# A change to a kernel

A Trainium2 kernel in raw Bass. Each change is traced through the code before it is run; then its result is given, and at the end why.

## The inputs

From the reference program:

~~~python
D_MODEL = 1024
BATCH = 1
SEQ = 512
DEPTH = 1
ATTN_WIDTH = 512
N_HEADS = 8
HEAD_DIM = 64
N_KV_GROUPS = 2
HEADS_PER_GROUP = N_HEADS // N_KV_GROUPS
KV_WIDTH = N_KV_GROUPS * HEAD_DIM
CMP_LEN = 32
CMP_STRIDE = 16
CMP_HIDDEN = 256
SEL_BLOCK = 64
SEL_TOPN = 16
WINDOW = 512
Q_BLOCK = 64
N_BRANCH = 3
ROPE_THETA = 10000.0
SSM_WIDTH = D_MODEL - ATTN_WIDTH
SSM_GROUP = 16
SSM_GROUPS = SSM_WIDTH // SSM_GROUP
SSM_STATE = 64
SSM_CHUNK = 128
DT_MIN = 1e-3
DT_MAX = 1e-1
EPS = 1e-6
IN_WIDTH = ATTN_WIDTH + 6 * KV_WIDTH + ATTN_WIDTH + N_BRANCH * N_HEADS + 2 * SSM_WIDTH
DEPTH_2 = 2
GRID_W = 64
NA_HEADS = 8
NA_HEAD_DIM = 64
NA_WIDTH = NA_HEADS * NA_HEAD_DIM
NA_WIN_R = 8
NA_WIN_C = 16
DA_HEADS = 4
DA_HEAD_DIM = 64
DA_V_DIM = 2 * DA_HEAD_DIM
DA_WIDTH = DA_HEADS * DA_V_DIM
MIX_WIDTH = NA_WIDTH + DA_WIDTH
IN_COLS = 4 * NA_WIDTH + 4 * DA_WIDTH
Q_BLOCK_2 = 128
T5_BUCKETS = 32
T5_MAX_EXACT = 8
T5_MAX_DIST = 128
NORM_EPS = 1e-6
SUBLN_EPS = 1e-5
def setup_inputs(seed=0):
    out = dict(first_inputs(seed))
    for name, value in second_inputs(seed + 1).items():
        if name != "x":
            out[name + "_2"] = value
    return out
def setup_inputs(seed=0):
    import zlib
    import numpy as np
    out = dict(_drawn_inputs(seed))
    spreads = {}
    factors = {'b_ada': 8.0,
     'norm_g': 8.0,
     'q_norm_g': 8.0,
     'k_cmp_norm_g': 8.0,
     'k_slc_norm_g': 8.0,
     'k_win_norm_g': 8.0,
     'cmp_pos_k': 8.0,
     'cmp_pos_v': 5.947,
     'cmp_w1_k': 3.843,
     'cmp_w2_k': 3.819,
     'ssm_a_re': 64.0,
     'ssm_a_im': 51.968,
     'ssm_log_dt': 64.0,
     'ssm_b_re': 64.0,
     'ssm_b_im': 64.0,
     'ssm_c_re': 64.0,
     'ssm_c_im': 60.88,
     'glu_b': 8.0,
     'norm_g_2': 6.3,
     'na_rpb_2': 7.061,
     'lambda_q2_2': 3.301,
     'subln_g_2': 8.0,
     'final_g_2': 28.415}
    for name, (base, spread) in spreads.items():
        noise = np.random.default_rng([zlib.crc32(name.encode()), seed]).standard_normal(out[name].shape)
        drawn = base * np.exp(spread * noise) if base else spread * noise
        out[name] = __import__('jax').numpy.asarray(drawn.astype(out[name].dtype))
    for name, factor in factors.items():
        out[name] = (out[name] * factor).astype(out[name].dtype)
    return out
~~~

## The kernel

This version passes the check below. Parts that the changes do not touch are left out, as marked.

~~~python
import math
from contextlib import ExitStack
import numpy as np
import concourse.bass as bass
from concourse import mybir
T = 512
D = 1024
P = 128
NT = T // P
KD = D // P
AW = 512
NH, HD, NG = 8, 64, 2
CL, CS, NCMP = 32, 16, 32
SG, SC, SN = 32, 16, 64
GP = SG // 2
LC = 8
NCH = T // LC
NAH, DAH, DAV = 8, 4, 128
GRID, GROWS = 64, 8
KCOL = [0, 8, 24, 32]
KW = 32 * GROWS
# ... lines 22 to 28 stand in the diff
SCALE = HD ** -0.5
GELU_A, GELU_B = math.sqrt(2.0 / math.pi), 0.044715
COLS = {}
ROWS = {}
CONS = {}
def _lay(table, names):
    at = 0
    for name, n in names:
        table[name] = (at, at + n)
        at += n
    return at
N_COLS = _lay(COLS, [("a_re", GP), ("a_im", GP), ("log_dt", GP), ("c", KD), ("norm_g", KD), ("b_ada", 2 * KD),
                     ("pos_k", 16), ("pos_v", 16), ("ssm_d", 4), ("glu_b", 4),
                     ("b_re", GP * SC), ("b_im", GP * SC), ("c_re", GP * SC), ("c_im", GP * SC),
# ... lines 43 to 49 stand in the diff
    fp32r = mybir.dt.float32r
    ALU = mybir.AluOpType
    ACT = mybir.ActivationFunctionType
    AX = mybir.AxisListType
    ADD, SUB, MUL, MAX, MIN = ALU.add, ALU.subtract, ALU.mult, ALU.max, ALU.min
    ctx = ExitStack()
    with ctx:
        def sb(name, n, parts=P):
            return ctx.enter_context(nc.sbuf_tensor(name, [parts, n], fp32))
        def sb2(name, n, dtype=fp32):
            return second.enter_context(nc.sbuf_tensor(name, [P, n], dtype))
        def sem(name):
            return ctx.enter_context(nc.semaphore(name))
        def cut(view, **dims):
            return view.rearrange("p (" + " ".join(dims) + ") -> p " + " ".join(dims), **dims)
# ... lines 65 to 71 stand in the diff
        small = sb("small", 640)
        ones_row = sb("ones_row", P)[0:1, :]
        with ExitStack() as first:
            sb1 = lambda name, n: first.enter_context(nc.sbuf_tensor(name, [P, n], fp32))
            hT_t = sb1("hT_t", KD * T)
            gate_b = sb1("gate_b", D)
            pw = sb1("pw", 5 * GP * (LC + 1))
            bb = sb1("bb", 3 * GP * SC)
# ... lines 80 to 91 stand in the diff
        y2 = cut(sb2("y2", NT * D)[:, :], i=NT, f=D)
        prob2 = cut(ring[:, 0:SLOT], b=8, t=T)
# ... lines 94 to 100 stand in the diff
        def col(name):
            return cols[:, COLS[name][0]:COLS[name][1]]
        def row(name):
            return rows[:, ROWS[name][0]:ROWS[name][1]]
        def con(name):
            return cons[:, CONS[name][0]:CONS[name][1]]
        x = cut(x_t[:, :], i=NT, f=D)
        hT = cut(hT_t[:, :], k=KD, t=T)
# ... lines 109 to 112 left out
        ident = con("ident")
# ... lines 114 to 140 left out
        qTr = cut(tmp_b[:, 0:2048], h=4, t=T)
# ... lines 142 to 147 left out
        mod_row = soft[0:1, 0:2 * D]
        hid_tok = soft[0:66, 0:512]
        u_again = cut(x_t[:, 0:2048], f=4, t=T)
        r8 = soft[:, 4 * T:4 * T + GP * NCH]
        qr = soft[:, 4 * T:5 * T]
        qtmp = soft[:, 5 * T:6 * T]
        ang = tmp_b[:, 0:1184]
# ... lines 155 to 161 stand in the diff
            sm_at[0] += n
            assert sm_at[0] <= 640
            return small[:, sm_at[0] - n:sm_at[0]]
        ss = stat(48)
        ssq = stat(16)
# ... lines 167 to 169 left out
        modA = stat(KD)
        modS = stat(KD)
# ... lines 172 to 184 left out
        k_dup = cut(bb[:, 0:512], b=2, g=NG, u=2, d=HD)
        hid, hid_t = pw[:, 0:256], pw[:, 256:512]
        spent = cols[:, COLS["b_re"][0]:COLS["c_im"][1]]
# ... lines 188 to 194 stand in the diff
            "y_out", "y_back", "x_back", "q_stats", "q_rstd", "q_ready", "q_T", "q_evac", "za_tanh", "y_pre", "y_tanh", "y_gelu",
            "glu_done", "glu_tanh", "ssm_ready", "cs_done", "cs_ready", "cs_exp", "cp_ready", "cp_T", "cp_evac", "co_done", "co_used",
            "gate_tanh", "scores_done", "scores_taken", "exp_done", "mixed", "pT_done", "pT_evac", "o_done", "o_used",
            "mix_ready", "mixT_done", "mixT_evac", "wo_done", "x_ready", "w_hi_ready", "w_split", "xT_lo", "mixT_lo", "mixT_moved", "gain_in", "yb_ready", "lam_dot", "lam_exp", "lam_ready", "g_tanh", "g_ready",
            "o_stats", "o_rstd", "n_stats", "n_rstd", "out_ready", "out_sent", "vec_step", "act_step", "pool_step", "bada_in")}
        arrive = [sem(f"weights_in_{k}") for k in range(SLOTS)]
        bias_in = [sem(f"bias_in_{k}") for k in range(2)]
# ... lines 202 to 225 left out
        UNITS_NA = [(i, h) for h in range(NAH) for i in range(NT)]
        UNITS_DA = [(i, h) for h in range(DAH) for i in range(NT)]
        U_DA = [len(UNITS1) + l * (len(UNITS_NA) + len(UNITS_DA)) for l in range(LAYERS)]
        U_NA = [u + len(UNITS_DA) for u in U_DA]
        ST_DA = [len(UNITS1) + l * (len(UNITS_NA) + 2 * len(UNITS_DA)) for l in range(LAYERS)]
        ST_NA = [s + 2 * len(UNITS_DA) for s in ST_DA]
# ... lines 232 to 241 left out
        KINDS = ("v", "g", "q", "k")
        KIND_COL = {"q": 0, "k": 1, "v": 2, "g": 3}
        def half_chunk(n):
# ... lines 245 to 247 left out
            c0 = 2048 * (j < 8) + 512 * KIND_COL[KINDS[j // 2 % 4]]
            return wide(w2in[l], c0 + (j % 2) * HC, HC)
        def pt2(l, j):
            return PT_B2 + 32 * l + 2 * j
        FIRST = [(0, 0), (1, 0), (0, 1), (1, 1)] + [(j, a) for j in range(2, 8) for a in range(2)]
        SECOND = [(j, a) for j in range(8, 16) for a in range(2)]
# ... lines 254 to 259 left out
        LOADS = NAH + DAH
        def bias_load(l, half, h):
            return LOADS * l + (h if half else DAH + h)
# ... lines 263 to 266 left out
        S_BANKS = [6, 7, 2, 3]
        EARLY = 2
        MIX_AT = 2 * KD + 2
        ROW_BANKS = [(4, 5), (2, 3), (4, 5), (6, 7)]
        def mix_bank(m):
            return bank[4 + m] if m < 4 else bank[4 + m % 2]
# ... lines 273 to 299 left out
        def _(pool):
            steps = [0]
            def settle(ins):
                ins.then_inc(S["pool_step"], 1)
                steps[0] += 1
                pool.wait_ge(S["pool_step"], steps[0])
# ... lines 306 to 314 left out
            pool.wait_ge(S["xT_done"], 2 * NT)
            settle(pool.memset(x2[:, :, :, T - 1:T + 2 * CS], 0.0))
            pool.wait_ge(S["params_in"], 48)
            settle(pool.tensor_copy(x2[:, 0, 0, T:T + 2 * CS:2], col("pos_k")))
            pool.tensor_copy(x2[:, 1, 0, T:T + 2 * CS:2], col("pos_v")).then_inc(S["x2_zero"], 1)
            pool.wait_ge(S["proj_evac"], PT_U + 4)
# ... lines 321 to 343 left out
            pool.wait_ge(S["gate_done"], 2)
            for i in range(NT):
                pool.dma_start(x[:, i, :], io["x"].rearrange("(r c) f -> c r f", r=GROWS)[16 * i:16 * (i + 1)]).then_inc(S["x_back"], 16)
            def load_bias(n):
# ... lines 348 to 351 left out
                pool.dma_start(bias_ring[:, n % 2, 0:src.shape[-1]], src).then_inc(bias_in[n % 2], 16)
            def x_rstd(r, parts):
                sums = cut(ssq, c=4, i=NT)
                for a in range(2):
                    pair = slice(2 * a, 2 * a + 2)
                    pool.wait_ge(S["n_stats"], 2 * r + a + 1)
                    if parts == 4:
# ... lines 359 to 365 stand in the diff
                pool.dma_start(gain, io["gains"][l]).then_inc(S["gain_in"], 16)
                x_rstd(l, 4 if l else 2)
                if l == LAYERS:
                    break
                at_ = LOADS * l
# ... lines 371 to 377 left out
        def _(act):
            steps = [0]
            def settle(ins):
                ins.then_inc(S["act_step"], 1)
                steps[0] += 1
                act.wait_ge(S["act_step"], steps[0])
# ... lines 384 to 389 stand in the diff
            act.activation(glu_hb, col("glu_b"), ACT.Copy, scale=0.5).then_inc(S["act_step"], 1)
            steps[0] += 1
            act.wait_ge(S["x_in"], 16 * NT)
# ... lines 393 to 396 left out
            ins.then_inc(S["x_stats"], 1)
            act.wait_ge(S["zr_ready"], 1)
            act.activation(th, zr, ACT.Tanh, scale=0.5).then_inc(S["em_ready"], 1)
            act.wait_ge(S["lam_dot"], 1)
            act.activation(lam_t, lam_t, ACT.Exp).then_inc(S["lam_exp"], 1)
            for i in range(NT):
                for b in range(2):
                    act.wait_ge(S["xT_done"], 2 * i + b + 1)
                    act.activation(hT[:, 4 * b:4 * b + 4, i * P:(i + 1) * P], cut(bank[6 + b][:, :], k=4, t=P), ACT.Copy)\
                        .then_inc(S["xT_evac"], 1)
            for c in range(4):
# ... lines 408 to 411 left out
                act.wait_ge(S["ada_done"], c + 1)
                act.activation(mod_row[:, c * 512:(c + 1) * 512], bank[c][0:1, :], ACT.Copy).then_inc(S["mod_row"], 1)
# ... lines 414 to 421 stand in the diff
            for f in range(4):
                src = proj(PT_U + f)[:, :].rearrange("p (n s) -> p s n", s=LC)
                act.activation(cut(uT[:, f * T:(f + 1) * T], s=LC, n=NCH), src, ACT.Copy).then_inc(S["proj_evac"], 1)
            act.wait_ge(S["x2_zero"], 1)
            for s in range(2):
# ... lines 427 to 430 left out
                ins.then_inc(S["proj_evac"], 1)
            for i in range(NT):
                src = proj(PT_KV + i)
                act.activation(kvs[:, i, :], src[:, 0:256], ACT.Copy).then_inc(S["proj_evac"], 1)
            act.wait_ge(S["cl_ready"], 1)
            for n in range(8):
                act.wait_ge(S["wt_done"], n + 1)
                dst = w_re if n < 4 else w_im
                act.activation(dst[:, (n % 4) * 512:(n % 4 + 1) * 512], bank[4 + n % 4][:, :], ACT.Copy).then_inc(S["wt_evac"], 1)
            for n in range(8):
# ... lines 441 to 443 left out
                act.activation(dst, cut(bank[4 + n % 4][0:SC, :], a=4, m=P), ACT.Copy).then_inc(S["kk_evac"], 1)
            for s in range(2):
                act.wait_ge(S["hid_done"], s + 1)
                act.activation(hid_tok[:, s * 256:(s + 1) * 256], bank[s][0:66, 0:256], ACT.Copy).then_inc(S["hid_evac"], 1)
            for i in range(NT):
# ... lines 449 to 451 left out
                act.activation(q_tok[:, i, :], src[:, :], ACT.Copy).then_inc(S["proj_evac"], 1)
            act.wait_ge(S["hid_ready"], 1)
            act.activation(hid_t, hid_t, ACT.Tanh, scale=GELU_A).then_inc(S["hid_tanh"], 1)
            for i in range(NT):
                src = proj(PT_KW + i)
                act.activation(kvw[:, i, :], src[:, 0:280], ACT.Copy).then_inc(S["proj_evac"], 1)
# ... lines 458 to 477 left out
            def move_q(i):
# ... lines 479 to 483 left out
                act.activation(kwT[:, :, tok], cut(bank[6][:, 256:512], g=NG, t=P), ACT.Copy).then_inc(S["q_evac"], 1)
# ... lines 485 to 493 left out
            act.activation(soft[:, 0:1024], soft[:, 0:1024], ACT.Exp, scale=SCALE).then_inc(S["cs_exp"], 1)
            act.wait_ge(S["gate_done"], 2)
            for c in range(2):
                act.activation(gate_b[:, c * 512:(c + 1) * 512], bank[6 + c][:, :], ACT.Copy).then_inc(S["gate_ready"], 1)
            for n in range(2):
                act.wait_ge(S["cp_T"], n + 1)
                act.activation(probT[:, n, :], bank[2 + n][:, :], ACT.Copy).then_inc(S["cp_evac"], 1)
            for f in range(4):
                act.wait_ge(S["glu_done"], f + 1)
                act.activation(cut(uT, f=4, t=T)[:, f, :], bank[4 + f][:, :], ACT.Tanh, scale=0.5,
                               bias=glu_hb[:, f:f + 1]).then_inc(S["glu_tanh"], 1)
# ... lines 505 to 509 left out
            def move_T(u, width):
# ... lines 511 to 514 left out
                act.activation(probT_of(u)[:, 0:width], bank[u % 2][:, 0:width], ACT.Copy).then_inc(S["pT_evac"], 1)
# ... lines 516 to 522 left out
            for f in range(4):
                act.wait_ge(S["mixT_done"], f + 1)
                act.activation(cut(hT[:, f, :], c=GRID, r=GROWS).rearrange("p c r -> p r c"),
# ... lines 526 to 532 stand in the diff
                    if n >= 2:
                        act.wait_ge(*half_used(n - 2))
                    ks = slice(0, KD) if k is None else slice(k, k + 1)
# ... lines 536 to 544 stand in the diff
                    act.activation(hT_hi[:, 4 * b:4 * b + 4, i * P:(i + 1) * P], cut(bank[ROW_BANKS[i][b]][:, :], k=4, t=P), ACT.Copy)\
                        .then_inc(S["xT_evac"], 1)
            def norm_stats(r, squares_of, n):
                for t in range(8):
                    squares_of(t)
                    if r and t in (1, 3):
                        split_hi(n - 2 + t // 2)
                    if t in (5, 7):
                        act.sem_inc(S["n_stats"], 1)
                    if t >= 6 and r < LAYERS:
                        split_hi(n + t - 6)
                        if t == 6:
                            rows_hi(r, 0)
                            rows_hi(r, 1)
                if r < LAYERS:
# ... lines 560 to 566 stand in the diff
                    per = 1 + half
                    u0, k0 = (U_DA if half else U_NA)[l], (ST_DA if half else ST_NA)[l]
                    for t, (j, a) in enumerate(FIRST if half else SECOND):
                        if t == 15:
                            for e in range(EARLY):
                                exp_step(k0 + e, T if half else KW)
                        kind, hb = KINDS[j // 2 % 4], j % 2
                        src = proj(pt2(l, 8 * (1 - half)) + t)
# ... lines 575 to 588 stand in the diff
                            act.activation(tanh2[:, toks, f], pair, ACT.Tanh, scale=0.5).then_inc(S["proj_evac"], 1)
                        if a and j % 8 < 7:
# ... lines 591 to 597 stand in the diff
                                exp_step(k0 + per * j + t, T if half else KW)
                        if LAG <= j < len(units) + LAG:
                            move_T(u0 + j - LAG, T if half else KW)
                        if half and j >= LAG_O:
# ... lines 602 to 604 left out
                            act.activation(o_all[:, i, h, :], bank[4 + (u0 + m) % 2][:, 0:DAV], ACT.Copy,
                                           scale=rinv_0[:, m % 8:m % 8 + 1]).then_inc(S["o_used"], 1)
# ... lines 607 to 619 stand in the diff
            def arrived(c):
                pe.wait_ge(arrive[c % SLOTS], landed(c))
            def freed(ins):
                ins.then_inc(S["w_free"], 1)
            def mm(out, lhsT, rhs, first, last):
                return pe.matmul(out, lhsT, rhs, start=first, stop=last)
            for i in range(NT):
                pe.wait_ge(S["params_in"], 48)
                pe.wait_ge(S["xn_ready"], i + 1)
                for b in range(2):
                    if i:
                        pe.wait_ge(S["xT_evac"], 2 * i + b - 1)
                    for k in range(4):
                        ins = pe.transpose(bank[6 + b][:, k * P:(k + 1) * P], xn[:, i % 2, (4 * b + k) * P:(4 * b + k + 1) * P], ident)
                    ins.then_inc(S["xT_done"], 1)
            def mod_columns(c):
                pe.wait_ge(S["mod_row"], c + 1)
# ... lines 637 to 639 left out
            pe.wait_ge(S["c_silu"], 1)
            for c in range(4):
# ... lines 642 to 645 left out
                ins.then_inc(S["ada_done"], 1)
                if c:
                    mod_columns(c - 1)
                pe.wait_ge(S["ada_done"], c + 1)
                pe.sem_inc(S["w_free"], 1)
            mod_columns(3).then_inc(S["mod_cols"], 1)
            def proj(p, lhsT, rhs, n, kt=KD):
# ... lines 653 to 658 stand in the diff
                proj(p, lambda k: w[:, k, f0:f0 + P], lambda k: hT[:, k, :], T)
            def proj_tok(p, w, i, f0, n):
                proj(p, lambda k: hT[:, k, i * P:(i + 1) * P], lambda k: w[:, k, f0:f0 + n], n)
# ... lines 662 to 668 stand in the diff
            used(PT_U + 4)
            arrived(CH_K)
# ... lines 671 to 706 left out
            pe.wait_ge(S["proj_evac"], PT_KV + 4)
# ... lines 708 to 715 left out
                pe.sem_inc(S["w_free"], 1)
# ... lines 717 to 781 left out
            pe.wait_ge(S["proj_evac"], PT_ZA + 4)
# ... lines 783 to 788 left out
            pe.wait_ge(S["csl_wide"], 1)
            pe.wait_ge(S["bada_in"], 16)
            for c in range(2):
# ... lines 792 to 796 left out
                ins.then_inc(S["gate_done"], 1)
                pe.wait_ge(S["gate_done"], c + 1)
                pe.sem_inc(S["w_free"], 1)
# ... lines 800 to 807 left out
            pe.wait_ge(S["gate_ready"], 2)
# ... lines 809 to 814 left out
            pe.sem_inc(S["w_free"], 1)
            pe.wait_ge(S["glu_tanh"], 4)
            for i in range(NT):
                pe.wait_ge(S["cp_evac"], i // 2 + 1)
                for g in range(NG):
                    ins = mm(bank[4 + i][:, g * 256:(g + 1) * 256], probT[:, i // 2, (2 * (i % 2) + g) * P:(2 * (i % 2) + g + 1) * P],
# ... lines 821 to 830 stand in the diff
                    pe.wait_ge(S["pT_evac"], u - 1)
                for b in range(blocks):
                    ins = pe.transpose(bank[u % 2][:, b * P:(b + 1) * P], src[:, b * P:(b + 1) * P], ident)
# ... lines 834 to 842 left out
            for j in range(n + 4):
                if j < n:
# ... lines 845 to 851 stand in the diff
                if j >= 4:
                    u = j - 4
# ... lines 854 to 860 left out
            def rows_T(r, i):
                pe.wait_ge(S["xn_ready"], NT * (r + 1) + i + 1)
                for b in range(2):
# ... lines 864 to 867 left out
                    ins.then_inc(S["xT_done"], 1)
# ... lines 869 to 871 left out
            pe.wait_ge(S["ssm_ready"], 4)
            for t in range(8):
# ... lines 874 to 876 left out
                if t >= 2:
                    pe.wait_ge(S["x_ready"], t - 1)
                for m in range(KD):
                    k = (m + 4) % KD
                    if m == 4 and t == 0:
                        pe.wait_ge(S["mixT_evac"], 4)
# ... lines 883 to 887 left out
                if i == 3:
                    pe.wait_ge(S["wo_done"], t + 1)
                    pe.sem_inc(S["w_free"], 1)
# ... lines 891 to 907 left out
            for l in range(LAYERS):
                for half in (1, 0):
                    k0, u0 = (ST_DA if half else ST_NA)[l], (U_DA if half else U_NA)[l]
                    pe.wait_ge(S["scores_taken"], k0)
# ... lines 912 to 914 left out
                    units = UNITS_DA if half else UNITS_NA
                    n = len(units)
# ... lines 917 to 929 stand in the diff
                        pe.wait_ge(S["proj_evac"], p - 3)
# ... lines 931 to 938 left out
                        ins.then_inc(S["proj_done"], 1)
                        if (j, a) == (10, 1):
                            pe.wait_ge(S["yb_ready"], l + 1)
                        if 10 <= j < 14 and a:
                            mix_T(y2, j - 6, j - 10)
                        if t == 14:
                            pe.wait_ge(S["proj_evac"], p)
                            if not half:
                                pe.wait_ge(S["mixT_moved"], 4 * (l + 1))
                            for e in range(EARLY):
                                score_2(e)
                    for j in range(n + LAG_O):
                        if j == 3 - half:
                            pe.wait_ge(S["proj_evac"], pt2(l, 8 * (2 - half)))
# ... lines 953 to 970 left out
                for f in range(4):
                    if f >= 2:
                        pe.wait_ge(S["mixT_lo"], KD * l + 4 + f - 1)
# ... lines 974 to 982 left out
        def _(dve):
            steps = [0]
            def settle(ins):
                ins.then_inc(S["vec_step"], 1)
                steps[0] += 1
                dve.wait_ge(S["vec_step"], steps[0])
# ... lines 989 to 1002 left out
            dve.tensor_scalar(csl, csl, 0.5, None, MUL).then_inc(S["c_silu"], 1)
# ... lines 1004 to 1015 left out
            for i in range(NT):
                if i >= 2:
                    dve.wait_ge(S["xT_done"], 2 * (i - 1))
                dve.tensor_scalar(xn[:, i % 2, :], x[:, i, :], rstd[:, i:i + 1], None, MUL).then_inc(S["xn_ready"], 1)
# ... lines 1020 to 1058 left out
            dve.wait_ge(S["mod_cols"], 1)
            b_ada = col("b_ada")
            tt(modS, bank[4][:, 0:KD], b_ada[:, 0:KD], ADD)
            stt(modA, bank[4][:, KD:2 * KD], 1.0, b_ada[:, KD:2 * KD], ADD, ADD)
            settle(dve.tensor_tensor(modA, modA, col("norm_g"), MUL))
# ... lines 1064 to 1071 stand in the diff
            tt(pw_im, pw_r, cut(sn[:, 0:144], j=LC + 1, g=GP), MUL)
            ts(pw_nim, pw_im, -1.0, None, MUL, ALU.bypass)
# ... lines 1074 to 1136 left out
            a0, a1, b0, b1, c0, c1 = (v[:, k * 1024:(k + 1) * 1024] for v in (tmp_a, tmp_b, tmp_c) for k in range(2))
# ... lines 1138 to 1209 left out
            cos, sin = (cut(con(n), i=NT, f=32) for n in ("cos", "sin"))
# ... lines 1211 to 1231 left out
                    dve.tensor_copy(csl_b, wide_b(csl, P)).then_inc(S["csl_wide"], 1)
# ... lines 1233 to 1259 left out
            dve.tensor_tensor(cs2, cs2, wide_b(m1, NCMP), SUB).then_inc(S["cs_ready"], 1)
# ... lines 1261 to 1264 left out
            dve.tensor_tensor(cs2, cs2, wide_b(m2, NCMP), MUL).then_inc(S["cp_ready"], 1)
            for f in range(4):
# ... lines 1267 to 1269 left out
                dve.scalar_tensor_tensor(hT[:, 4 + f, :].rearrange("p (n s r) -> p s r n", s=LC, r=GROWS),
                                         cut(g, s=LC, r=GROWS, n=NCH // GROWS), 0.5,
                                         cut(zsT[:, f, :], s=LC, r=GROWS, n=NCH // GROWS), MUL, MUL).then_inc(S["ssm_ready"], 1)
# ... lines 1273 to 1279 left out
            def take_scores(k, width, bias, scale):
                dve.wait_ge(S["scores_done"], k + 1)
                first = k < len(UNITS1)
                last = k - (4 if first else 8)
                if last >= (0 if first else len(UNITS1)):
                    dve.wait_ge(S["pT_done"], unit_of(last) + 1)
                dve.tensor_tensor_reduce(prob_of(k)[:, 0:width], bank[S_BANKS[k % 4]][:, 0:width], bias, -scale, 3.0e38, ADD, MIN,
                                         negm[:, k % 8:k % 8 + 1]).then_inc(S["scores_taken"], 1)
            def out_1(u):
                i, br, h = UNITS1[u]
                dve.wait_ge(S["o_done"], u + 1)
                r = slice(u % 8, u % 8 + 1)
                settle(dve.reciprocal(rinv[:, r], ssum[:, r]))
                tt(rg[:, r], rinv[:, r], gt[:, i, h, 1 + br:2 + br], MUL)
# ... lines 1294 to 1300 stand in the diff
                    take_scores(j, width, causal[:, T - width:T], SCALE)
                if j >= 4:
# ... lines 1303 to 1308 left out
            def split_lo(n, k=None):
                if n < HCS * LAYERS:
                    dve.wait_ge(S["w_hi_ready"], n + 1)
                    ks = slice(0, KD) if k is None else slice(k, k + 1)
                    ins = dve.tensor_tensor(w_lo[:, n % 2, ks], raw_w[:, n % 2, ks], w_hi[:, n % 2, ks].bitcast(fp32), SUB)
                    if ks.stop == KD:
# ... lines 1315 to 1321 stand in the diff
                dve.wait_ge(S["gain_in"], 16 * (r + 1))
                dve.wait_ge(S["n_rstd"], 2 * r + a + 1)
                for i in range(2 * a, 2 * a + 2):
                    if r == LAYERS:
                        dve.scalar_tensor_tensor(x[:, i, :], x[:, i, :], rstd[:, i:i + 1], gain, MUL, MUL).then_inc(S["out_ready"], 1)
                    else:
                        dve.wait_ge(S["xT_done"], 2 * (NT * (r + 1) + i - 1))
                        dve.scalar_tensor_tensor(xn[:, i % 2, :], x[:, i, :], rstd[:, i:i + 1], gain, MUL, MUL).then_inc(S["xn_ready"], 1)
            def rows_lo(r, i):
                for b in range(2):
                    dve.wait_ge(S["xT_evac"], 2 * (NT * (r + 1) + i) + b + 1)
                    at_ = (slice(4 * b, 4 * b + 4), slice(i * P, (i + 1) * P))
                    dve.tensor_tensor(hT_lo[:, at_[0], at_[1]], cut(bank[ROW_BANKS[i][b]][:, :], k=4, t=P),
                                      hT_hi[:, at_[0], at_[1]].bitcast(fp32), SUB).then_inc(S["xT_lo"], 1)
# ... lines 1336 to 1351 left out
            def add_1(r):
# ... lines 1353 to 1357 left out
                dve.tensor_tensor(xs, t, xs, ADD).then_inc(S["x_ready"], 1)
            residual(0, add_1, 0)
# ... lines 1360 to 1366 stand in the diff
                            dve.wait_ge(S["proj_evac"], pt2(l, j + 1))
# ... lines 1368 to 1375 stand in the diff
                        r0, r1_ = (slice((k + t) % 8, (k + t) % 8 + 1) for t in range(2))
                        dve.reciprocal(rinv_0[:, j % 8:j % 8 + 1], ssum[:, r0])
# ... lines 1378 to 1381 left out
                    def out_2(j):
# ... lines 1383 to 1385 left out
                        k = k0 + j
                        r = slice(k % 8, k % 8 + 1)
                        settle(dve.reciprocal(rinv[:, r], ssum[:, r]))
# ... lines 1389 to 1404 stand in the diff
                            out_2(j - LAG_O)
# ... lines 1406 to 1412 stand in the diff
                        sqv = soft[:, 0:2048].rearrange("p (r e) -> p r e", e=DAV)
                        dve.wait_ge(S["pT_done"], U_DA[l] + len(UNITS_DA))
# ... lines 1415 to 1420 left out
                        yb = y2[:, :, 512:1024]
                        dve.tensor_tensor(yb, o_all.rearrange("p i h e -> p i (h e)"), yb, MUL).then_inc(S["yb_ready"], 1)
# ... lines 1423 to 1429 stand in the diff
                    xs = x[:, 2 * a:2 * a + 2, (j - 16) * HC:(j - 15) * HC]
                    dve.tensor_tensor(xs, cut(bank[6 + t % 2][:, :], i=2, f=HC), xs, ADD).then_inc(S["x_ready"], 1)
# ... lines 1432 to 1436 left out
def constants():
    f = np.float32
    p, tok = np.arange(P), np.arange(T).reshape(NT, P).T
    inv = (f(1.0) / (f(10000.0) ** (np.arange(0, HD, 2, dtype=f) / f(HD)))).astype(f)
# ... lines 1441 to 1447 stand in the diff
        "power": np.broadcast_to(np.arange(LC + 1, dtype=f), (P, LC + 1)),
    }
    return np.ascontiguousarray(np.concatenate([parts[n] for n in CONS], 1).astype(f))
def kernel(**inputs):
# ... lines 1452 to 1454 left out
    pair = lambda v: v[0].reshape(GP, 2, SN, -1).transpose(1, 2, 0, 3).reshape(P, -1)
    columns = lambda v, n: v.reshape(n, P).T
    cols = {
# ... lines 1458 to 1477 left out
    na_bias = np.where(inside, a["na_rpb_2"][:, :, dr, dc], np.float32(NEG)).reshape(LAYERS, NAH, P, NT * KW)
    slide = np.arange(896)
    rel = (slide % GROWS - qr[:, None]) * GRID + slide // GROWS - 48 - qc[:, None]
    t5_bias = a["t5_table_2"][t5_bucket(rel)].transpose(2, 0, 1)
    arrays = {
        "x": a["x"][0], "gate_bias": a["b_ada"][:, 2 * D:3 * D], "w_ada": a["w_ada"][0], "w_in": a["w_in"][0], "glu_w": a["glu_w"][0],
        "cmp_w1_k": a["cmp_w1_k"][0], "cmp_w1_v": a["cmp_w1_v"][0], "w_out": a["w_out"][0],
# ... lines 1485 to 1491 stand in the diff
    sent, io = {}, {}
    for name, v in arrays.items():
        sent[f"in_{name}"] = np.ascontiguousarray(v)
        io[name] = nc.dram_tensor(f"in_{name}", v.shape, mybir.dt.from_np(v.dtype), kind="ExternalInput").ap()
    io["out"] = nc.dram_tensor("out", (T, D), mybir.dt.float32, kind="ExternalOutput").ap()
# ... lines 1497 to 1499 left out
~~~

## The check

Each version is built for the chip and then run in the instruction-level simulator with its race detector on. The run must end, and the outputs must be finite and agree with the reference within bounds. A version can fail by a data race, a semaphore race, a deadlock, NaN or inf, wrong values, a read of memory that it has not written, or a refusal by the build. The simulator fills memory that was never written with NaN and refuses most reads of bytes that still belong to an earlier tile.

## Change 1, to the kernel above

~~~diff
--- before.py
+++ after.py
@@ -22,7 +22,7 @@
 LAYERS = 2
 SLOT = KD * 512
 SLOTS = 2
-ARENA = 24368
+ARENA = 23664
 HC = 256
 NEG = -1.0e30
 EPS, SUB_EPS = 1e-6, 1e-5
@@ -43,7 +43,7 @@
                      ("w2_k", 2 * HD), ("w2_v", 2 * HD)])
 N_ROWS = _lay(ROWS, [("q_g", HD), ("kc_g", HD), ("ks_g", HD), ("kw_g", HD), ("sub_g", LAYERS * DAV),
                      ("lq1", LAYERS * HD), ("lk1", LAYERS * HD), ("lq2", LAYERS * HD), ("lk2", LAYERS * HD)])
-N_CONS = _lay(CONS, [("ident", P), ("causal", T), ("cmask", NT * NCMP), ("cos", NT * 32), ("sin", NT * 32),
+N_CONS = _lay(CONS, [("ident", P), ("cmask", NT * NCMP), ("cos", NT * 32), ("sin", NT * 32),
                      ("chunk", NCH), ("power", LC + 1)])
 def build(nc, io):
     fp32 = mybir.dt.float32
@@ -65,7 +65,6 @@
         ring = sb("ring", SLOTS * SLOT)
         x_t = sb("x_t", NT * D)
         xn_t = sb("xn_t", 2 * NG * (T + 2 * CS))
-        cols = sb("cols", N_COLS)
         rows = sb("rows", N_ROWS)
         cons = sb("cons", N_CONS)
         soft = sb("soft", 6 * T)
@@ -80,12 +79,11 @@
             cmp_m = sb1("cmp_m", 2 * NT * NH)
             kc_sb = sb1("kc_sb", 3 * HD)
             arena = sb1("arena", ARENA)
+            cols = sb1("cols", N_COLS)
+            causal = sb1("causal", T)[:, :]
         second = ctx.enter_context(ExitStack())
-        qT2 = cut(sb2("qT2", 4 * T)[:, :], h=4, t=T)
-        kT2 = cut(sb2("kT2", 4 * T)[:, :], h=4, t=T)
-        v_mid = cut(sb2("v_mid", (NT - 1) * 512)[:, :], i=NT - 1, f=512)
+        q_hi, q_lo, k_hi, k_lo = (cut(sb2(n, 4 * T, fp32r)[:, :], h=4, t=T) for n in ("q_hi", "q_lo", "k_hi", "k_lo"))
         bias_ring = cut(sb2("bias_ring", 2 * 1024)[:, :], b=2, j=1024)
-        gain = sb2("gain", D)[:, :]
         hT_hi, hT_lo = (cut(sb2(n, KD * T, fp32r)[:, :], k=KD, t=T) for n in ("hT_hi", "hT_lo"))
         w_hi, w_lo = (cut(sb2(n, 2 * KD * HC, fp32r)[:, :], b=2, k=KD, n=HC) for n in ("w_hi", "w_lo"))
         v2 = cut(sb2("v2", NT * 512)[:, :], i=NT, f=512)
@@ -94,7 +92,8 @@
         tanh2 = cut(ring[:, 0:NT * 512], i=NT, f=512)
         raw_w = cut(ring[:, SLOT:2 * SLOT], b=2, k=KD, n=HC)
         probT2 = cut(soft[:, 0:4 * T], b=4, t=T)
-        squares = cut(soft[:, 4 * T:6 * T], b=2, f=512)
+        gain = soft[:, 4 * T:6 * T]
+        v_mid = cut(xn_t[:, 0:(NT - 1) * 512], i=NT - 1, f=512)
         bank = [ctx.enter_context(nc.psum_tensor(f"bank{i}", [P, 512], fp32)) for i in range(8)]
         u_dram = nc.dram_tensor("u_dram", (AW, LC, NCH), fp32, kind="Internal").ap()
         y_dram = nc.dram_tensor("y_dram", (AW, LC, NCH), fp32, kind="Internal").ap()
@@ -155,7 +154,7 @@
         ang2 = tmp_c[:, 0:1184]
         ang3 = tmp_a[:, 0:1184]
         zth = cut(tmp_c, f=4, t=T)
-        mixT = cut(xn_t[:, 0:2048], m=4, t=T)
+        mixT = [y2[:, :, 512 + m * P:512 + (m + 1) * P] for m in range(4)]
         o_all = cut(xn_t[:, 0:2048], i=NT, h=DAH, e=DAV)
         sm_at = [0]
         def stat(n):
@@ -188,7 +187,7 @@
         vdup = cut(spent[:, 0:512], k=2, g=NG, m=P)
         vblk = cut(spent[:, 512:1024], g=NG, f=256)
         S = {n: sem(n) for n in (
-            "params_in", "x_in", "x_stats", "x_rstd", "xn_ready", "c_tanh", "c_silu", "ada_done", "mod_row", "mod_cols", "mod_ready", "h_ready", "csl_wide", "gate_done", "gate_ready", "xT_done", "xT_evac", "proj_done", "proj_evac", "w_free",
+            "params_in", "x_in", "x_stats", "x_rstd", "xn_ready", "c_tanh", "c_silu", "ada_done", "mod_row", "causal_in", "mod_cols", "mod_ready", "h_lower", "h_upper", "qk_hi", "csl_wide", "gate_done", "gate_ready", "xT_done", "xT_evac", "proj_done", "proj_evac", "w_free",
             "dt_ready", "zr_ready", "em_ready", "sin_ready", "ang_ready", "wt_ready", "wt_done", "wt_evac", "cl_ready", "kk_done", "kk_evac",
             "toe_zero", "toe_in", "x2_zero", "u_out", "u_back", "v_used", "hid_evac", "hidT_done", "hid_done", "hid_ready", "hid_tanh", "hid_gelu", "kc_done",
             "kc_stats", "kc_rstd", "kc_ready", "kc_T", "kc_evac", "vc_done", "vblk_ready", "v_done", "state_ready", "y_done", "y_evac",
@@ -359,7 +358,7 @@
                         settle(pool.tensor_tensor(sums[:, 0:2, pair], sums[:, 0:2, pair], sums[:, 2:4, pair], ADD))
                     settle(pool.tensor_tensor(ss[:, pair], sums[:, 0, pair], sums[:, 1, pair], ADD))
                     inv_root(2, D, EPS, "n_rstd", at_=2 * a)
-            pool.wait_ge(S["ssm_ready"], 4)
+            pool.wait_ge(S["x_ready"], 1)
             for l in range(LAYERS + 1):
                 if l:
                     pool.wait_ge(S["xn_ready"], NT * (l + 1))
@@ -384,6 +383,7 @@
             act.dma_start(cols[:, :], io["cols"]).then_inc(S["params_in"], 16)
             act.dma_start(cons[:, :], io["cons"]).then_inc(S["params_in"], 16)
             act.dma_start(rows[:, :], io["rows"]).then_inc(S["params_in"], 16)
+            act.dma_start(causal, io["causal"]).then_inc(S["causal_in"], 16)
             act.wait_ge(S["params_in"], 48)
             act.activation(csl, col("c"), ACT.Tanh, scale=0.5).then_inc(S["c_tanh"], 1)
             act.activation(s1, col("log_dt"), ACT.Exp).then_inc(S["dt_ready"], 1)
@@ -414,8 +414,8 @@
             act.wait_ge(S["mod_ready"], 1)
             act.wait_ge(S["xT_evac"], 2 * NT)
             for k in range(4, KD):
-                ins = act.activation(hT[:, k, :], hT[:, k, :], ACT.Identity, scale=modA[:, k:k + 1], bias=modS[:, k:k + 1])
-            ins.then_inc(S["h_ready"], 1)
+                act.activation(hT[:, k, :], hT[:, k, :], ACT.Identity, scale=modA[:, k:k + 1], bias=modS[:, k:k + 1])\
+                    .then_inc(S["h_upper"], 1)
             def proj(p):
                 act.wait_ge(S["proj_done"], p + 1)
                 return bank[p % 4]
@@ -526,7 +526,7 @@
                                cut(mix_bank(f)[:, :], r=GROWS, c=GRID), ACT.Copy).then_inc(S["mixT_evac"], 1)
             def mixT_hi(l, m, f, src):
                 act.wait_ge(S["mixT_done"], 4 + KD * l + m + 1)
-                act.activation(hT_hi[:, f, :], src, ACT.Copy).then_inc(S["mixT_evac"], 1)
+                act.activation(cut(hT_hi[:, f, :], i=NT, t=P), src, ACT.Copy).then_inc(S["mixT_evac"], 1)
             def split_hi(n, k=None):
                 if n < HCS * LAYERS:
                     act.wait_ge(half_in[n % 2], 16 * (n // 2 + 1))
@@ -536,9 +536,9 @@
                     ins = act.activation(w_hi[:, n % 2, ks], raw_w[:, n % 2, ks], ACT.Copy)
                     if ks.stop == KD:
                         ins.then_inc(S["w_hi_ready"], 1)
-            def square(ready, part, i, c0, n):
+            def square(ready, part, i, c0, n, place):
                 act.wait_ge(S["x_ready"], ready)
-                settle(act.activation(squares[:, i % 2, 0:n], x[:, i, c0:c0 + n], ACT.Square, accum_out=ssq[:, part * NT + i:part * NT + i + 1]))
+                settle(act.activation(place[:, 0:n], x[:, i, c0:c0 + n], ACT.Square, accum_out=ssq[:, part * NT + i:part * NT + i + 1]))
             def rows_hi(r, i):
                 for b in range(2):
                     act.wait_ge(S["xT_done"], 2 * (NT * (r + 1) + i) + b + 1)
@@ -560,7 +560,7 @@
                     rows_hi(r, 2)
                     rows_hi(r, 3)
             act.wait_ge(S["ssm_ready"], 4)
-            norm_stats(0, lambda t: square(t + 1, t // 4, t % 4, t // 4 * 512, 512), 0)
+            norm_stats(0, lambda t: square(t + 1, t // 4, t % 4, t // 4 * 512, 512, bank[6]), 0)
             for l in range(LAYERS):
                 for half in (1, 0):
                     units = UNITS_DA if half else UNITS_NA
@@ -575,14 +575,10 @@
                         pair = cut(src[:, :], i=2, f=HC)
                         toks, f = slice(2 * a, 2 * a + 2), slice(hb * HC, (hb + 1) * HC)
                         if kind == "q":
-                            act.activation(qT2[:, 2 * hb + a, :], src[:, :], ACT.Copy, scale=SCALE).then_inc(S["proj_evac"], 1)
+                            act.activation(q_hi[:, 2 * hb + a, :], src[:, :], ACT.Copy, scale=SCALE).then_inc(S["qk_hi"], 1)
                         elif kind == "k":
-                            act.activation(kT2[:, 2 * hb + a, :], src[:, :], ACT.Copy).then_inc(S["proj_evac"], 1)
+                            act.activation(k_hi[:, 2 * hb + a, :], src[:, :], ACT.Copy).then_inc(S["qk_hi"], 1)
                         elif kind == "v":
-                            if not half:
-                                lo_, hi_ = (slice(0, 2), slice(1, 2)) if a == 0 else (slice(2, 3), slice(0, 2))
-                                act.activation(v_mid[0:64, lo_, f], pair[64:P, 0:2 - a], ACT.Copy)
-                                act.activation(v_mid[64:P, slice(0, 1) if a == 0 else slice(1, 3), f], pair[0:64, hi_], ACT.Copy)
                             act.activation(v2[:, toks, f], pair, ACT.Copy).then_inc(S["proj_evac"], 1)
                         else:
                             act.activation(y2[:, toks, half * 512 + hb * HC:half * 512 + (hb + 1) * HC], pair, ACT.Copy, scale=0.5)
@@ -591,7 +587,12 @@
                             split_hi(HCS * l + j + 2)
                         if a and 10 <= j < 14:
                             act.wait_ge(S["mixT_done"], 4 + KD * l + j - 9)
-                            act.activation(mixT[:, j - 10, :], mix_bank(j - 10)[:, :], ACT.Copy).then_inc(S["mixT_moved"], 1)
+                            act.activation(mixT[j - 10], cut(mix_bank(j - 10)[:, :], i=NT, t=P), ACT.Copy).then_inc(S["mixT_moved"], 1)
+                        if a and j == 10:
+                            act.wait_ge(S["yb_ready"], l + 1)
+                            act.wait_ge(S["proj_evac"], pt2(l, 10))
+                            settle(act.activation(v_mid[0:64], v2[64:P, 0:NT - 1], ACT.Copy))
+                            settle(act.activation(v_mid[64:P], v2[0:64, 1:NT], ACT.Copy))
                     for j in range(len(units) + (LAG_O if half else LAG)):
                         for t in range(per):
                             if EARLY // per <= j < len(units):
@@ -607,13 +608,13 @@
                         if 1 <= j <= KD:
                             split_hi(HCS * l + 8 * (2 - half) + 1, j - 1)
                         if not half and MIX_AT <= j < MIX_AT + 4:
-                            mixT_hi(l, j - MIX_AT, 4 + j - MIX_AT, mixT[:, j - MIX_AT, :])
+                            mixT_hi(l, j - MIX_AT, 4 + j - MIX_AT, mixT[j - MIX_AT])
                 for f in range(4):
-                    mixT_hi(l, 4 + f, f, bank[4 + f % 2][:, :])
+                    mixT_hi(l, 4 + f, f, cut(bank[4 + f % 2][:, :], i=NT, t=P))
                 def squares_of(t):
                     j, a = OUTS[t]
                     for i in range(2 * a, 2 * a + 2):
-                        square(8 * (l + 1) + t + 1, j - 16, i, (j - 16) * HC, HC)
+                        square(8 * (l + 1) + t + 1, j - 16, i, (j - 16) * HC, HC, bank[0])
                 norm_stats(l + 1, squares_of, HCS * (l + 1))
         @block.tensor
         def _(pe):
@@ -653,6 +654,8 @@
                 if p >= 4:
                     pe.wait_ge(S["proj_evac"], p - 3)
                 for k in range(kt):
+                    if p == 0:
+                        pe.wait_ge(S["h_lower" if k < 4 else "h_upper"], k % 4 + 1)
                     ins = mm(bank[p % 4][:, 0:n], lhsT(k), rhs(k), k == 0, k == kt - 1)
                 ins.then_inc(S["proj_done"], 1)
             def proj_T(p, w, f0):
@@ -662,7 +665,6 @@
             def used(p):
                 pe.wait_ge(S["proj_done"], p)
                 pe.sem_inc(S["w_free"], 1)
-            pe.wait_ge(S["h_ready"], 2)
             arrived(CH_U)
             for f in range(4):
                 proj_T(PT_U + f, slot(CH_U, KD, 512), f * P)
@@ -821,10 +823,12 @@
                              vblk[:, g, :], True, True)
             ins.then_inc(S["co_done"], 1)
             pe.wait_ge(S["co_used"], 1)
-            def score(k, lhsT, rhs, width):
+            def score(k, products, width):
                 if k >= 4:
                     pe.wait_ge(S["scores_taken"], k - 3)
-                mm(bank[S_BANKS[k % 4]][:, 0:width], lhsT, rhs, True, True).then_inc(S["scores_done"], 1)
+                for m, (lhsT, rhs) in enumerate(products):
+                    ins = mm(bank[S_BANKS[k % 4]][:, 0:width], lhsT, rhs, m == 0, m == len(products) - 1)
+                ins.then_inc(S["scores_done"], 1)
             def turn(u, src, blocks, ready, count):
                 pe.wait_ge(S[ready], count)
                 if u >= 2:
@@ -845,7 +849,7 @@
                     i, br, h = UNITS1[j]
                     hf = slice((h % 2) * HD, (h % 2 + 1) * HD)
                     kT = kwT if br else ksT
-                    score(j, qTr[hf, h // 2, i * P:(i + 1) * P], kT[hf, h // 4, 0:(i + 1) * P], (i + 1) * P)
+                    score(j, [(qTr[hf, h // 2, i * P:(i + 1) * P], kT[hf, h // 4, 0:(i + 1) * P])], (i + 1) * P)
                 if 2 <= j < n + 2:
                     u = j - 2
                     turn(u, prob_of(u), UNITS1[u][0] + 1, "exp_done", u + 1)
@@ -917,13 +921,13 @@
                     def score_2(e):
                         if half:
                             i, h = units[e // 2]
-                            hf = slice(e % 2 * HD, (e % 2 + 1) * HD)
-                            score(k0 + e, qT2[hf, h, i * P:(i + 1) * P], kT2[hf, h, :], T)
+                            q_at = (slice(e % 2 * HD, (e % 2 + 1) * HD), h, slice(i * P, (i + 1) * P))
+                            k_at = (q_at[0], h, slice(0, T))
                         else:
                             i, h = units[e]
-                            hf = slice((h % 2) * HD, (h % 2 + 1) * HD)
-                            at_ = KCOL[i] * GROWS
-                            score(k0 + e, qT2[hf, h // 2, i * P:(i + 1) * P], kT2[hf, h // 2, at_:at_ + KW], KW)
+                            q_at = (slice((h % 2) * HD, (h % 2 + 1) * HD), h // 2, slice(i * P, (i + 1) * P))
+                            k_at = (q_at[0], h // 2, slice(KCOL[i] * GROWS, KCOL[i] * GROWS + KW))
+                        score(k0 + e, [(q_hi[q_at], k_hi[k_at]), (q_lo[q_at], k_hi[k_at]), (q_hi[q_at], k_lo[k_at])], T if half else KW)
                     for t, (j, a) in enumerate(FIRST if half else SECOND):
                         p = pt2(l, 8 * (1 - half)) + t
                         pe.wait_ge(S["w_split"], HCS * l + j + 1)
@@ -1064,8 +1068,7 @@
             dve.sem_inc(S["mod_ready"], 1)
             dve.wait_ge(S["xT_evac"], 2 * NT)
             for k in range(4):
-                ins = dve.tensor_scalar(hT[:, k, :], hT[:, k, :], modA[:, k:k + 1], modS[:, k:k + 1], MUL, ADD)
-            ins.then_inc(S["h_ready"], 1)
+                dve.tensor_scalar(hT[:, k, :], hT[:, k, :], modA[:, k:k + 1], modS[:, k:k + 1], MUL, ADD).then_inc(S["h_lower"], 1)
             dve.wait_ge(S["sin_ready"], 2)
             sn, cn = ang3, ang2
             tt(pw_re, pw_r, cut(cn[:, 0:144], j=LC + 1, g=GP), MUL)
@@ -1294,7 +1297,7 @@
                 o = mix[:, i, h * HD:(h + 1) * HD]
                 dve.scalar_tensor_tensor(o, bank[4 + u % 2][:, (h // 4) * HD:(h // 4 + 1) * HD], rg[:, r], o, MUL, ADD).then_inc(S["o_used"], 1)
             n = len(UNITS1)
-            causal = con("causal")
+            dve.wait_ge(S["causal_in"], 16)
             for j in range(n + 4):
                 if j < n:
                     width = (UNITS1[j][0] + 1) * P
@@ -1315,7 +1318,7 @@
                         ins.then_inc(S["w_split"], 1)
             def mixT_lo(l, m, f, src):
                 dve.wait_ge(S["mixT_evac"], 4 + KD * l + m + 1)
-                dve.tensor_tensor(hT_lo[:, f, :], src, hT_hi[:, f, :].bitcast(fp32), SUB).then_inc(S["mixT_lo"], 1)
+                dve.tensor_tensor(cut(hT_lo[:, f, :], i=NT, t=P), src, cut(hT_hi[:, f, :].bitcast(fp32), i=NT, t=P), SUB).then_inc(S["mixT_lo"], 1)
             dve.wait_ge(S["x_back"], 16 * NT)
             dve.wait_ge(S["gate_ready"], 2)
             def norm_rows(r, a):
@@ -1360,7 +1363,31 @@
             for l in range(LAYERS):
                 for half in (1, 0):
                     u0, k0 = (U_DA if half else U_NA)[l], (ST_DA if half else ST_NA)[l]
-                    for j in range(8 * (1 - half), 8 * (2 - half)):
+                    units = UNITS_DA if half else UNITS_NA
+                    n = len(units)
+                    def take_2(e):
+                        i, h = units[e // (1 + half)]
+                        m = bias_load(l, half, h)
+                        dve.wait_ge(bias_in[m % 2], 16 * (m // 2 + 1))
+                        if half:
+                            at_ = (NT - 1 - i) * P
+                            take_scores(k0 + e, T, bias_ring[:, m % 2, at_:at_ + T], 1.0)
+                        else:
+                            take_scores(k0 + e, KW, bias_ring[:, m % 2, i * KW:(i + 1) * KW], 1.0)
+                    for t, (j, a) in enumerate(FIRST if half else SECOND):
+                        if t == 15:
+                            for e in range(EARLY):
+                                take_2(e)
+                        kind = KINDS[j // 2 % 4]
+                        if kind in "qk":
+                            p = pt2(l, 8 * (1 - half)) + t
+                            hi_, lo_ = (q_hi, q_lo) if kind == "q" else (k_hi, k_lo)
+                            f = 2 * (j % 2) + a
+                            dve.wait_ge(S["qk_hi"], 16 * l + 8 * (1 - half) + t - 7)
+                            dve.scalar_tensor_tensor(lo_[:, f, :], bank[p % 4][:, :], SCALE if kind == "q" else 1.0,
+                                                     hi_[:, f, :].bitcast(fp32), MUL, SUB).then_inc(S["proj_evac"], 1)
+                        if not a:
+                            continue
                         if j % 8 < 7:
                             split_lo(HCS * l + j + 2)
                         if j % 8 == 3:
@@ -1368,8 +1395,6 @@
                             for i in range(NT):
                                 g = y2[:, i, half * 512:(half + 1) * 512]
                                 stt(g, tanh2[:, i, :], 1.0, g, ADD, MUL)
-                    units = UNITS_DA if half else UNITS_NA
-                    n = len(units)
                     def combine(j):
                         k = k0 + 2 * j
                         dve.wait_ge(S["exp_done"], k + 2)
@@ -1389,16 +1414,9 @@
                         o = y2[:, i, h * HD:(h + 1) * HD]
                         dve.scalar_tensor_tensor(o, bank[4 + u % 2][:, (h % 2) * HD:(h % 2 + 1) * HD], rinv[:, r], o, MUL, MUL).then_inc(S["o_used"], 1)
                     for j in range(n + LAG_O):
-                        if j < n:
-                            i, h = units[j]
-                            m = bias_load(l, half, h)
-                            dve.wait_ge(bias_in[m % 2], 16 * (m // 2 + 1))
-                            if half:
-                                at_ = (NT - 1 - i) * P
-                                for t in range(2):
-                                    take_scores(k0 + 2 * j + t, T, bias_ring[:, m % 2, at_:at_ + T], 1.0)
-                            else:
-                                take_scores(k0 + j, KW, bias_ring[:, m % 2, i * KW:(i + 1) * KW], 1.0)
+                        for e in range((1 + half) * j, min((1 + half) * (j + 1), (1 + half) * n)):
+                            if e >= EARLY:
+                                take_2(e)
                         if half and 1 <= j <= n:
                             combine(j - 1)
                         if j >= LAG_O and not half:
@@ -1406,7 +1424,7 @@
                         if KD < j <= 2 * KD:
                             split_lo(HCS * l + 8 * (2 - half) + 1, j - KD - 1)
                         if not half and MIX_AT <= j < MIX_AT + 4:
-                            mixT_lo(l, j - MIX_AT, 4 + j - MIX_AT, mixT[:, j - MIX_AT, :])
+                            mixT_lo(l, j - MIX_AT, 4 + j - MIX_AT, mixT[j - MIX_AT])
                     if half:
                         dve.wait_ge(S["o_used"], U_DA[l] + len(UNITS_DA))
                         of = o_all.rearrange("p i h e -> p (i h) e")
@@ -1423,7 +1441,7 @@
                 dve.wait_ge(S["o_used"], U_NA[l] + len(UNITS_NA))
                 dve.sem_inc(S["mix_ready"], 1)
                 for f in range(4):
-                    mixT_lo(l, 4 + f, f, bank[4 + f % 2][:, :])
+                    mixT_lo(l, 4 + f, f, cut(bank[4 + f % 2][:, :], i=NT, t=P))
                 def add_2(t):
                     j, a = OUTS[t]
                     dve.wait_ge(S["wo_done"], 8 * (l + 1) + t + 1)
@@ -1441,7 +1459,6 @@
     angle = tok[:, :, None].astype(f) * inv
     parts = {
         "ident": np.eye(P, dtype=f),
-        "causal": np.where(np.arange(T)[None] - (T - P) > p[:, None], f(NEG), f(0)),
         "cmask": np.where(np.arange(NCMP) * CS + CL - 1 <= tok[:, :, None], f(0), f(NEG)).reshape(P, -1),
         "cos": np.cos(angle).reshape(P, -1), "sin": np.sin(angle).reshape(P, -1),
         "chunk": np.broadcast_to(np.arange(NCH, dtype=f), (P, NCH)),
@@ -1485,7 +1502,9 @@
         "w_in_2": a["w_in_2"], "w_out_2": a["w_out_2"],
         "cols": np.concatenate([cols[n] for n in COLS], 1),
         "rows": np.concatenate([np.broadcast_to(a[rows[n]].reshape(1, -1), (P, ROWS[n][1] - ROWS[n][0])) for n in ROWS], 1),
-        "cons": constants(), "na_bias": na_bias, "t5_bias": t5_bias,
+        "cons": constants(),
+        "causal": np.where(np.arange(T)[None] - (T - P) > np.arange(P)[:, None], np.float32(NEG), np.float32(0)),
+        "na_bias": na_bias, "t5_bias": t5_bias,
         "gains": np.broadcast_to(np.concatenate([a["norm_g_2"], a["final_g_2"][None]])[:, None], (LAYERS + 1, P, D)),
     }
     nc = bacc.Bacc("TRN2", target_bir_lowering=False, num_devices=1)
~~~

### Trace

1. The diff in order.
- ARENA goes from 24368 to 23664. "causal" leaves CONS and becomes its own input, tile and semaphore.
- cols moves to the first overlay. qT2/kT2 become q_hi, q_lo, k_hi, k_lo. gain moves to soft[4T:6T], v_mid to xn_t, mixT to y2's upper half. squares goes.
- h_ready splits into h_lower and h_upper; qk_hi is new. Pool's gate is now x_ready 1.
- ACT: squares land in bank[6] or bank[0], q/k high parts are written, v_mid is built after j == 10.
- PE: p == 0 waits per k, and scores use three products.
- DVE: early take_2, and low parts that raise proj_evac.

2. Does it fit?
- N_COLS is 120 + 1024 + 256 = 1400. N_ROWS is 1024. N_CONS is 1097 - 512 = 585.
- Outer words: 8192 + 4096 + 2176 + 1024 + 585 + 3072 + 640 + 128 = 19913.
- First: 4096 + 1024 + 720 + 768 + 64 + 192 + 23664 + 1400 + 512 = 32440.
- Second: 8192 + 2048 + 8192 + 8192 + 2048 + 4096 = 32768.
- The worst case is 52681 words, 210724 bytes. The Trainium skill's SBUF page leaves about 208 KiB, so it fits by about 2,100 bytes. The slicing of the arena is in left-out lines, so its new size cannot be checked against them.

3. Do second-overlay tiles hit live first-overlay data?
- bias_ring now sits at 8192..10240, over arena words 1328..3376. Pool fills it after `pool.wait_ge(S["x_ready"], 1)`.
- x_ready 1 needs wo t=0, which needs `mixT_evac` 4, hence all stage-1 attention.
- k_hi (4096..6144) covers gate_b, whose reader add_1 ends before the layer's xn rows 2 and 3 exist. q_hi and q_lo cover hT, read by wo matmuls that precede the layer's projections on PE.
- cols and causal lie under y2, first written in layer 0. No printed later line reads them.

4. Is gain safe in soft[4T:6T]?
- The old squares filled that whole range from x_ready 1 on, so add_1's scratch could not live there safely.
- The new load has the same lower bound. Later loads wait `xn_ready, NT * (l + 1)`, after every read of the old gain. sqv and probT2 stop at 2048 = 4T.

5. First projection. For k=0..3 the wait is h_lower 1..4, for k=4..7 it is h_upper 1..4. DVE and ACT raise them once per k. The guard fires only if PT_U is 0; PT_U's value is not printed, but U is the first projection and its wait stood directly before it. Later projections follow on the same PE queue.

6. causal: ACT issues the DMA with causal_in 16, and DVE waits 16 before the first `take_scores`. The array is (128, 512) float32, matching the tile.

7. Can proj_evac be met by a wrong increment, now that ACT and DVE both raise it?
- In each half t=0..7 are v and g (ACT) and t=8..15 are q and k (DVE).
- PE before t=8 waits count 5, ACT's t=4. DVE at t=8 waits qk_hi = 16l + 8(1-half) + 1, raised by ACT after its t=7 evacuation. At t=15 it waits for the eighth.
- In the next half PE starts only after the `j == 3 - half` wait for all sixteen. ACT therefore cannot run ahead of DVE's last increments. Counts rise in index order.

8. Early scores.
- At t=14 PE waits proj_evac ≥ p, so t ≤ 13 are evacuated. Scores e=0,1 use f=0: q from t=8, k from t=12. Both are complete, low parts included.
- DVE takes e=0,1 at t=15 before its own t=15 subtraction. ACT's exp_step at t=15 waits for exactly those takes.
- PE's t=15 needs only count p-3. ACT then writes k_hi and DVE subtracts, so there is no cycle.
- In the main loop half=1 skips j=0 (e=0,1), then takes 2,3 at j=1 and 62.. style pairs to the end; with 16 units the last pair is 30,31. half=0 skips e=0,1 and ends at 31.

9. Correction to step 8's wording: DA has 4·4 = 16 units and 32 scores, so the last pair is 30,31 and nothing higher exists. NA has 8·4 = 32 units, last e=31.

10. Split arithmetic: for q, lo is bank·SCALE minus hi, with SCALE = 1/8 exact, the same scale ACT used; for k the scale is 1.0. Three products hi·hi, lo·hi, hi·lo start once and stop once in one bank. DVE takes one PSUM and one SBUF tensor.

11. v_mid.
- Old pieces gave v_mid[0:64, i] = v2[64:, i] and v_mid[64:, i] = v2[0:64, i+1]; the new copies are equal.
- o_all shares xn_t, and `yb_ready` l+1 follows its last read. `proj_evac` pt2(l, 10) covers v at t=0..3. Both copies settle before ACT's t=6 increment, and PE waits all sixteen before the outputs.

12. mixT in y2. `mix_T(y2, j - 6, j - 10)` reads columns 512 + 128(j-10); ACT overwrites that same chunk after mixT_done. DVE in half 0 touches columns 0..511 only. The i, P split matches the bank order.

13. Squares in PSUM.
- r=0 uses bank[6]: ACT has evacuated mix chunk f=2 before, and row 3 comes only after the second n_stats. Stage-1 wo's bank is left out.
- r=1 uses bank[0], while wo uses 6 and 7. Could next layer's projection t=0 (bank 0 if PT_B2 is a multiple of 4) start while `squares_of(7)` still writes?
- ACT does rows_hi 0 and 1 at t=6, before `squares_of(7)`, and FIRST begins with two a=0 pieces. If PE projects before rows 2 and 3, and DVE splits chunk 0 before norm_rows(r, 1), nothing printed orders them. The Trainium skill's PSUM page makes two engines in one bank × quadrant at once an error.
- If rows 2 and 3, or DVE's second norm_rows, come first, n_rstd 2r+2 closes it. The residual body and PE's row placement are left out, so this stays open.

14. Forecast. Space, overlays, counters and early scores close on printed lines. The riskiest new access is ACT's squares in bank[0]; the wait that would close it is `dve.wait_ge(S["n_rstd"], 2 * r + a + 1)` with a=1, whose place before the first projection is not visible. No printed line yields a certain fault, so a pass is the likelier result, with a data race on bank 0 the main alternative.

Verdict before the run: it passes the check (chance of passing: 68 in 100).

### Result

The version passed the check.

## Why change 1 passed

A near version failed with a data race:

~~~text
RaceCondition: Single-core race (core 0)
READ(v2) without proper synchronization with prior op WRITE(v2) which is Activation instruction #376, but this READ is only synchronized with Activation instructions through #375.
Prior Instruction I-1169 : ACT Activation wait:S[proj_done]>=45 out=[dt.float32@v2_set+256:[[2048, 128], [512, 2], [1, 256]]] in=[dt.float32@bank0_set:[[512, 128], [1, 512]], 0, 1, 0] func=ActivationFunctionType.Copy  update:S[proj_evac]++1
Current Instruction I-1187 : ACT Activation wait:S[yb_ready]>=1 out=[dt.float32@xn_t_set:[[2176, 64], [1, 1536]]] in=[dt.float32@v2_set+131072:[[2048, 64], [1, 1536]], 0, 1, 0] func=ActivationFunctionType.Copy  update:S[act_step]++1
~~~

From that version to this one:

~~~diff
--- before.py
+++ after.py
@@ -591,4 +591,5 @@
                         if a and j == 10:
                             act.wait_ge(S["yb_ready"], l + 1)
+                            act.wait_ge(S["proj_evac"], pt2(l, 10))
                             settle(act.activation(v_mid[0:64], v2[64:P, 0:NT - 1], ACT.Copy))
                             settle(act.activation(v_mid[64:P], v2[0:64, 1:NT], ACT.Copy))
~~~

The place that could most easily have broken is `v_mid`. ACT copies it out of `v2`, whose last pieces ACT itself wrote only a few instructions earlier. In the half with `SECOND`, the v pieces are t=0..3 and the copies come after t=5, `(10, 1)`. The line that keeps this right is `act.wait_ge(S["proj_evac"], pt2(l, 10))`.

The message fixes the numbers. I-1169 waits `proj_done` >= 45, so its piece is p=44, and its output at offset 256 is j=9, a=0, which is t=2. Hence PT_B2 = 26 and `pt2(0, 10)` = 46, which needs pieces 42..45.

Without that line, PE's wait of p - 3 = 44 before piece 47 covers only pieces through 43. ACT receives that through `mixT_done`. This fits "only synchronized with Activation instructions through #375", with #376 as piece 44. `yb_ready` orders the reuse of `xn_t`, not `v2`.

The deciding rule is that order on one engine's queue does not order a write before a later read of it. The message enforces this. The Trainium skill's Vector page supports it: it measured stale same-engine reads on VectorE, and on ScalarE for an accumulator output used as the next `scale`. This exact ACT copy on a chip is not run.

The trace in hindsight. The forecast was right. Step 11 decided it: it names the `proj_evac` wait and its cover, t=0..3.

Step 4 is false in "filled that whole range from x_ready 1 on": the square at x_ready 1 fills only 4T..5T, and 5T..6T follows at x_ready 2.

Step 12 is false in "DVE in half 0 touches columns 0..511 only": it writes only those, but `mixT_lo` in that half reads `mixT[j - MIX_AT]`, which lies in columns 512..1023. Those reads wait on `mixT_evac`.

The case step 13 asks about, "bank 0 if PT_B2 is a multiple of 4", does not arise: PT_B2 is 26, so layer 1's t=0 and t=1 use banks 2 and 3. Bank 0 comes at t=2, p=60, a v piece for token rows 2 and 3, whose `xn` rows wait on the second `n_rstd` and so on all squares.

Step 3 (that add_1 ends before xn rows 2 and 3 exist), step 5 (PT_U) and step 8 (`exp_step`) rested on left-out lines, as did step 13; the pass settles those in the simulator only.

To carry over. When a copy is moved behind the instructions that produce its source on the same engine, work out which of those writes the existing waits cover, and check that a wait or an explicit drain reaches the last of them.
